# Hand-synchronised two-layer trunk in raw Bass: stick-breaking attention, multi-scale pool mixer and two SwiGLU blocks, with split float32r matmuls

A Trainium2 kernel in raw Bass, reviewed for correctness before it was run.

## The reference

~~~python
import jax, jax.numpy as jnp
from jax import lax
import numpy as np
D_MODEL = 1024
BATCH = 1
SEQ = 512
DEPTH = 2
N_MIXERS = 2
N_HEADS = 16
HEAD_DIM = D_MODEL // N_HEADS
ATTN_WIDTH = N_HEADS * HEAD_DIM
Q_BLOCK = 128
POOL_WINDOWS = (2, 4, 8, 16)
N_POOL_GROUPS = len(POOL_WINDOWS)
POOL_GROUP_DIM = D_MODEL // N_POOL_GROUPS
D_FF = ((8 * D_MODEL // 3 + 255) // 256) * 256
N_ATTN_LAYERS = (DEPTH + 1) // 2
N_POOL_LAYERS = DEPTH // 2
EPS = 1e-6
kernel_name = "stickbreak_pool_interleaved_trunk"
def rmsnorm(x, g):
    xf = x.astype(jnp.float32)
    y = xf * lax.rsqrt(jnp.mean(xf * xf, axis=-1, keepdims=True) + EPS)
    return (y * g.astype(jnp.float32)).astype(x.dtype)
def stick_breaking_attention(h, w_qkv, q_gain, k_gain, w_o):
    B, S, _ = h.shape
    qkv = jnp.einsum('bsd,de->bse', h, w_qkv).reshape(B, S, 3, N_HEADS, HEAD_DIM)
    q = rmsnorm(qkv[:, :, 0], q_gain).transpose(0, 2, 1, 3)
    k = rmsnorm(qkv[:, :, 1], k_gain).transpose(0, 2, 1, 3)
    v = qkv[:, :, 2].transpose(0, 2, 1, 3)
    scale = HEAD_DIM ** -0.5
    n_blocks = S // Q_BLOCK
    q_blocks = q.reshape(B, N_HEADS, n_blocks, Q_BLOCK, HEAD_DIM).transpose(2, 0, 1, 3, 4)
    key_pos = jnp.arange(S)
    def one_block(args):
        q_blk, blk_idx = args
        q_pos = blk_idx * Q_BLOCK + jnp.arange(Q_BLOCK)
        z = jnp.einsum('bhqd,bhkd->bhqk', q_blk, k).astype(jnp.float32) * scale
        mask = key_pos[None, :] < q_pos[:, None]
        log_1m = jnp.where(mask, jax.nn.log_sigmoid(-z), 0.0)
        tail = lax.cumsum(log_1m, axis=3, reverse=True) - log_1m
        a = jnp.where(mask, jnp.exp(jax.nn.log_sigmoid(z) + tail), 0.0)
        return jnp.einsum('bhqk,bhkd->bhqd', a.astype(v.dtype), v)
    o = lax.map(one_block, (q_blocks, jnp.arange(n_blocks)))
    o = o.transpose(1, 3, 0, 2, 4).reshape(B, S, ATTN_WIDTH)
    return jnp.einsum('bse,ed->bsd', o, w_o)
def multiscale_pool_mixer(h, w_grp, scale):
    B, S, D = h.shape
    hf = h.astype(jnp.float32).reshape(B, S, N_POOL_GROUPS, POOL_GROUP_DIM)
    csum = jnp.cumsum(hf, axis=1)
    pos = jnp.arange(S)
    pooled = []
    for g, w in enumerate(POOL_WINDOWS):
        cg = csum[:, :, g]
        lagged = jnp.pad(cg, ((0, 0), (w, 0), (0, 0)))[:, :S]
        count = jnp.minimum(pos + 1, w).astype(jnp.float32)[None, :, None]
        pooled.append((cg - lagged) / count - hf[:, :, g])
    p = jnp.stack(pooled, axis=2).astype(h.dtype)
    y = jnp.einsum('bsgc,gce->bsge', p, w_grp).reshape(B, S, D)
    return y * scale
def swiglu_ffn(h, w_gu, w_down):
    gu = jnp.einsum('bsd,df->bsf', h, w_gu)
    gate, up = gu[..., :D_FF], gu[..., D_FF:]
    return jnp.einsum('bsf,fd->bsd', jax.nn.silu(gate) * up, w_down)
def setup_inputs(seed: int = 0) -> dict:
    key = jax.random.key(seed)
    ks = jax.random.split(key, 12)
    f32 = jnp.float32
    x = jax.random.normal(ks[0], (BATCH, SEQ, D_MODEL), f32)
    mix_norm = 1.0 + 0.02 * jax.random.normal(ks[1], (DEPTH, D_MODEL), f32)
    ffn_norm = 1.0 + 0.02 * jax.random.normal(ks[2], (DEPTH, D_MODEL), f32)
    attn_w_qkv = jax.random.normal(ks[3], (N_ATTN_LAYERS, D_MODEL, 3 * ATTN_WIDTH), f32) * D_MODEL ** -0.5
    attn_q_norm = 1.0 + 0.02 * jax.random.normal(ks[4], (N_ATTN_LAYERS, HEAD_DIM), f32)
    attn_k_norm = 1.0 + 0.02 * jax.random.normal(ks[5], (N_ATTN_LAYERS, HEAD_DIM), f32)
    attn_w_o = jax.random.normal(ks[6], (N_ATTN_LAYERS, ATTN_WIDTH, D_MODEL), f32) * ATTN_WIDTH ** -0.5
    pool_w = jax.random.normal(ks[7], (N_POOL_LAYERS, N_POOL_GROUPS, POOL_GROUP_DIM, POOL_GROUP_DIM), f32) * POOL_GROUP_DIM ** -0.5
    pool_scale = 1.0 + 0.02 * jax.random.normal(ks[8], (N_POOL_LAYERS, D_MODEL), f32)
    ffn_w_gu = jax.random.normal(ks[9], (DEPTH, D_MODEL, 2 * D_FF), f32) * D_MODEL ** -0.5
    ffn_w_down = jax.random.normal(ks[10], (DEPTH, D_FF, D_MODEL), f32) * D_FF ** -0.5
    return {"x": x, "mix_norm": mix_norm, "ffn_norm": ffn_norm,
            "attn_w_qkv": attn_w_qkv, "attn_q_norm": attn_q_norm, "attn_k_norm": attn_k_norm,
            "attn_w_o": attn_w_o, "pool_w": pool_w, "pool_scale": pool_scale,
            "ffn_w_gu": ffn_w_gu, "ffn_w_down": ffn_w_down}
def reference(x, mix_norm, ffn_norm, attn_w_qkv, attn_q_norm, attn_k_norm, attn_w_o,
              pool_w, pool_scale, ffn_w_gu, ffn_w_down):
    for i in range(DEPTH):
        j = i // N_MIXERS
        h = rmsnorm(x, mix_norm[i])
        if i % N_MIXERS == 0:
            x = x + stick_breaking_attention(h, attn_w_qkv[j], attn_q_norm[j], attn_k_norm[j], attn_w_o[j])
        else:
            x = x + multiscale_pool_mixer(h, pool_w[j], pool_scale[j])
        h = rmsnorm(x, ffn_norm[i])
        x = x + swiglu_ffn(h, ffn_w_gu[i], ffn_w_down[i])
    return x
_drawn_inputs = setup_inputs
def setup_inputs(seed=0):
    import zlib
    import numpy as np
    out = dict(_drawn_inputs(seed))
    spreads = {}
    factors = {'mix_norm': 2.856,
     'ffn_norm': 3.239,
     'attn_q_norm': 8.0,
     'attn_k_norm': 8.0,
     'pool_scale': 5.133}
    for name, (base, spread) in spreads.items():
        noise = np.random.default_rng([zlib.crc32(name.encode()), seed]).standard_normal(out[name].shape)
        drawn = base * np.exp(spread * noise) if base else spread * noise
        out[name] = __import__('jax').numpy.asarray(drawn.astype(out[name].dtype))
    for name, factor in factors.items():
        out[name] = (out[name] * factor).astype(out[name].dtype)
    return out
~~~

## The kernel

A first version; none has passed the check yet.

The kernel runs the whole two-layer trunk on one core with activations held transposed, features on partitions. Each float32 operand is split into a rounded float32r high part and a residual, and three matmul passes recover near-float32 products. Weights stream through three slots (load, high part on ScalarE, low part on VectorE, matmul), and attention for one head pair overlaps the projections of the next. The stick-breaking tail is a triangular matmul accumulated onto the scores already in PSUM.

~~~python
from contextlib import ExitStack
import numpy as np
import concourse.bass as bass
from concourse import mybir
F32, F32R, BF16, I32 = mybir.dt.float32, mybir.dt.float32r, mybir.dt.bfloat16, mybir.dt.int32
ALU, ACT = mybir.AluOpType, mybir.ActivationFunctionType
P = 128
D, SEQ, HEADS, HD = 1024, 512, 16, 64
DFF = 2816
EPS = 1e-6
KT = D // P
FT = DFF // P
QB = SEQ // P
PAIRS = HEADS // 2
WINDOWS = (2, 4, 8, 16)
PAD = max(WINDOWS)
UK = 8
DOWN_UNITS = ((0, 8), (8, 16), (16, FT))
MASKED = -1e30
ZOFF = (0, 512, 1024, 896)
ZW = tuple(SEQ - P * i for i in range(QB))
ZCOLS = sum(ZW)
USE_WO = PAIRS
USE_GU = (USE_WO + KT // 2, USE_WO + KT // 2 + FT + KT + 1)
USE_DOWN = (USE_GU[0] + FT, USE_GU[1] + FT)
USE_POOL = USE_DOWN[0] + KT
USE_DOWN2 = (PAIRS, PAIRS + KT)
RES_WO, RES_DOWN, RES_POOL = 0, (KT, 3 * KT), 2 * KT
V_MIX, V_FFN, V_SCALE, V_Q, V_K = 0, 2 * KT, 4 * KT, 5 * KT, 5 * KT + 1
def build(nc, x_in, vec_in, inv_in, wqkv, wo, wgu, wdown, wpool, out):
    ctx = ExitStack()
    def sb(name, shape, dt=F32, where=ctx):
        return where.enter_context(nc.sbuf_tensor(name, shape, dt))
    def sem(name):
        return ctx.enter_context(nc.semaphore(name))
    with ctx:
        X = sb("X", [P, KT, SEQ])
        HH = sb("HH", [P, KT, SEQ], F32R)
        HL = sb("HL", [P, KT, SEQ], F32R)
        RAW = [sb(f"RAW{s}", [P, UK * P]) for s in range(3)]
        WH = [sb(f"WH{s}", [P, UK * P], F32R) for s in range(3)]
        WL = [sb(f"WL{s}", [P, UK * P], F32R) for s in range(3)]
        R = sb("R", [P, SEQ])
        SQ = sb("SQ", [P, SEQ])
        SQSUM = sb("SQSUM", [P, SEQ])
        VEC = sb("VEC", [P, 5 * KT + 2])
        INV = sb("INV", [P, len(WINDOWS), 1, PAD])
        EPSC = sb("EPSC", [P, 1])
        ONES = sb("ONES", [P, P])
        PAIRONES = sb("PAIRONES", [P, P])
        IDENT = sb("IDENT", [P, P])
        IDENTB = sb("IDENTB", [P, P], BF16)
        MASKB = sb("MASKB", [P, P], BF16)
        TRIF = sb("TRIF", [P, P])
        NEGTRI = sb("NEGTRI", [P, P], F32R)
        NEGONES = sb("NEGONES", [P, P], F32R)
        with ExitStack() as start:
            XSQ = sb("XSQ", [P, KT, SEQ], where=start)
            HF0 = sb("HF0", [P, KT, SEQ], where=start)
        with ExitStack() as attn:
            OH = sb("OH", [P, PAIRS, SEQ], F32R, attn)
            OL = sb("OL", [P, PAIRS, SEQ], F32R, attn)
            QKF = [sb(f"{n}F", [P, SEQ], where=attn) for n in "QK"]
            QKH = [sb(f"{n}H", [P, SEQ], F32R, attn) for n in "QK"]
            QKL = [sb(f"{n}L", [P, SEQ], F32R, attn) for n in "QK"]
            VT = sb("VT", [P, SEQ], where=attn)
            VH = sb("VH", [P, QB, 4, HD], F32R, attn)
            VL = sb("VL", [P, QB, 4, HD], F32R, attn)
            RS = sb("RS", [P, SEQ], where=attn)
            E = [sb(f"E{h}", [P, ZCOLS], where=attn) for h in range(2)]
            SP = [sb(f"SP{h}", [P, ZCOLS], where=attn) for h in range(2)]
            AH = [sb(f"AH{h}", [P, ZCOLS], F32R, attn) for h in range(2)]
            AL = [sb(f"AL{h}", [P, ZCOLS], F32R, attn) for h in range(2)]
        with ExitStack() as ffn:
            FH = sb("FH", [P, FT, SEQ], F32R, ffn)
            FL = sb("FL", [P, FT, SEQ], F32R, ffn)
            G = sb("G", [P, SEQ], where=ffn)
            S = sb("S", [P, SEQ], where=ffn)
            U = sb("U", [P, SEQ], where=ffn)
            A = sb("A", [P, SEQ], where=ffn)
        Y = [G, S]
        with ExitStack() as pool_mix:
            HP = sb("HP", [P, KT, PAD + SEQ], where=pool_mix)
            WIN = [sb(f"WIN{i}", [P, 2, PAD + SEQ], where=pool_mix) for i in range(2)]
            WINP = [sb(f"WINP{i}", [P, 2, PAD + SEQ], where=pool_mix) for i in range(2)]
            PD = [sb(f"PD{i}", [P, 2, SEQ], where=pool_mix) for i in range(2)]
            W16 = sb("W16", [P, 2, PAD], where=pool_mix)
        PS = ctx.enter_context(nc.psum_tensor("PS", [P, 8 * 512], F32))
        def bank(b, n=1):
            return PS[:, b * 512:(b + n) * 512]
        Z = [bank(0, 3)[:, 0:ZCOLS], bank(3, 3)[:, 0:ZCOLS]]
        PROJ, MISC = bank(6), bank(7)
        RES = [bank(6), bank(5)]
        GATE, UP = bank(0), bank(1)
        x_loaded = [sem(f"x_loaded{i}") for i in range(4)]
        vec_loaded, inv_loaded = sem("vec_loaded"), sem("inv_loaded")
        raw_full = [sem(f"raw_full{s}") for s in range(3)]
        hi_ready = [sem(f"hi_ready{s}") for s in range(3)]
        lo_ready = [sem(f"lo_ready{s}") for s in range(3)]
        unit_done = [sem(f"unit_done{s}") for s in range(3)]
        stored = [sem(f"stored{i}") for i in range(2)]
        made, const_ready, tri_ready, vzero = sem("made"), sem("const_ready"), sem("tri_ready"), sem("vzero")
        eps_ready, gain_ready, ones_ready = sem("eps_ready"), sem("gain_ready"), sem("ones_ready")
        xsq_done, stats_done, ln_done, r_ready = sem("xsq_done"), sem("stats_done"), sem("ln_done"), sem("r_ready")
        hf_done, hh_done, hl_done = sem("hf_done"), sem("hh_done"), sem("hl_done")
        sq_zero, sq_one, sqsum_done = sem("sq_zero"), sem("sq_one"), sem("sqsum_done")
        resid_done = sem("resid_done")
        proj_copied, qksq_done, norm_done = sem("proj_copied"), sem("qksq_done"), sem("norm_done")
        rs_done, qkn_done, qkh_done, qkl_done = sem("rs_done"), sem("qkn_done"), sem("qkh_done"), sem("qkl_done")
        misc_read = sem("misc_read")
        vt_done, vh_done = sem("vt_done"), sem("vh_done")
        z_done, abs_done, exp_done, l_done = sem("z_done"), sem("abs_done"), sem("exp_done"), sem("l_done")
        sp_done, sph_done, spl_done, tail_done = sem("sp_done"), sem("sph_done"), sem("spl_done"), sem("tail_done")
        prob_done, ph_done, pl_done = sem("prob_done"), sem("ph_done"), sem("pl_done")
        o_done, oh_done = sem("o_done"), sem("oh_done")
        g_done, s_done, u_done, a_done = sem("g_done"), sem("s_done"), sem("u_done"), sem("a_done")
        fh_done, fl_done = sem("fh_done"), sem("fl_done")
        hp_done, padz, win_done, winp_done = sem("hp_done"), sem("padz"), sem("win_done"), sem("winp_done")
        pd_done, pdh_done, pdl_done, pool_done = sem("pd_done"), sem("pdh_done"), sem("pdl_done"), sem("pool_done")
        block = ctx.enter_context(nc.Block())
        @block.sync
        def _(sp):
            def load(slot, use, src, tiles=UK):
                if not (isinstance(use, int) and use == 0):
                    sp.wait_ge(lo_ready[slot], use)
                sp.dma_start(RAW[slot][:, 0:tiles * P], src).then_inc(raw_full[slot], 16)
            sp.dma_start(VEC[:], vec_in).then_inc(vec_loaded, 16)
            for i in range(4):
                sp.dma_start(X[:, 2 * i:2 * i + 2, :], x_in[:, 2 * i:2 * i + 2, :]).then_inc(x_loaded[i], 16)
            for j in range(3):
                load(j, 0, wqkv[0, j])
            sp.dma_start(INV[:], inv_in).then_inc(inv_loaded, 16)
            with sp.Fori(1, PAIRS) as n:
                for j in range(3):
                    load(j, n, wqkv[n, j])
            with sp.Fori(0, KT // 2) as i:
                for j in range(2):
                    load(j, i + USE_WO, wo[i, j])
            for layer in range(2):
                with sp.Fori(0, FT) as f:
                    for j in range(2):
                        load(j, f + USE_GU[layer], wgu[layer, f, j])
                with sp.Fori(0, KT) as c:
                    for j, (k0, k1) in enumerate(DOWN_UNITS):
                        use = c + (USE_DOWN2[layer] if j == 2 else USE_DOWN[layer])
                        load(j, use, wdown[layer, c, :, k0 * P:k1 * P], k1 - k0)
                if layer == 0:
                    for j in range(2):
                        load(j, USE_POOL, wpool[j])
            with sp.Fori(0, KT // 2) as i:
                for j in range(2):
                    sp.wait_ge(resid_done, 2 * i + (RES_DOWN[1] + j + 1))
                    sp.dma_start(out[:, 2 * i + j, :], Y[j][:]).then_inc(stored[j], 16)
            for j in range(2):
                sp.wait_ge(stored[j], 16 * (KT // 2))
        @block.gpsimd
        def _(pool):
            nc.gpsimd.memset(IDENT[:], 0.0).then_inc(made, 1)
            nc.gpsimd.memset(IDENTB[:], 0.0).then_inc(made, 1)
            nc.gpsimd.memset(MASKB[:], MASKED).then_inc(made, 1)
            nc.gpsimd.memset(TRIF[:], -1.0).then_inc(made, 1)
            nc.gpsimd.memset(PAIRONES[:], 0.0).then_inc(made, 1)
            pool.wait_ge(made, 5)
            for t in (IDENT, IDENTB):
                nc.gpsimd.affine_select(out=t[:], in_=t[:], compare_op=ALU.not_equal, fill=1.0, base=0,
                                        pattern=[[-1, P]], channel_multiplier=1).then_inc(const_ready, 1)
            nc.gpsimd.affine_select(out=MASKB[:], in_=MASKB[:], compare_op=ALU.is_ge, fill=0.0, base=0,
                                    pattern=[[-1, P]], channel_multiplier=1).then_inc(const_ready, 1)
            nc.gpsimd.affine_select(out=TRIF[:], in_=TRIF[:], compare_op=ALU.is_ge, fill=0.0, base=0,
                                    pattern=[[-1, P]], channel_multiplier=1).then_inc(const_ready, 1)
            for h in range(2):
                pool.wait_ge(const_ready, 4 + h)
                nc.gpsimd.memset(PAIRONES[h * HD:(h + 1) * HD, h * HD:(h + 1) * HD], 1.0).then_inc(const_ready, 1)
            pool.wait_ge(hl_done, KT)
            nc.gpsimd.memset(VH[:].bitcast(F32), 0.0).then_inc(vzero, 1)
            nc.gpsimd.memset(VL[:].bitcast(F32), 0.0).then_inc(vzero, 1)
            def qk_square(n, j):
                pool.wait_ge(proj_copied, 3 * n + (j + 1))
                if not (isinstance(n, int) and 2 * n + j == 0):
                    pool.wait_ge(norm_done, 2 * n + j)
                nc.gpsimd.tensor_tensor(SQ[:], QKF[j][:], QKF[j][:], ALU.mult).then_inc(qksq_done, 1)
            def qk_lo(n, j):
                pool.wait_ge(qkh_done, 2 * n + (j + 1))
                nc.gpsimd.tensor_tensor(QKL[j][:], QKF[j][:], QKH[j][:].bitcast(F32), ALU.subtract)\
                    .then_inc(qkl_done, 1)
            def qk_lane(n):
                qk_square(n, 0)
                qk_square(n, 1)
                qk_lo(n, 0)
                qk_lo(n, 1)
            qk_lane(0)
            with pool.Fori(1, PAIRS) as n:
                qk_lane(n)
            def square_sum(round_, first, tiles):
                if round_ == 0:
                    pool.wait_ge(norm_done, 2 * PAIRS)
                else:
                    pool.wait_ge(stats_done, round_ + 1)
                nc.gpsimd.memset(SQSUM[:], 0.0).then_inc(sq_zero, 1)
                pool.wait_ge(sq_zero, round_ + 1)
                with pool.Fori(0, tiles) as c:
                    pool.wait_ge(resid_done, c + (first + 1))
                    pool.wait_ge(vec_loaded, 16)
                    nc.gpsimd.tensor_tensor(SQ[:], X[:, c, :], X[:, c, :], ALU.mult).then_inc(sq_one, 1)
                    pool.wait_ge(sq_one, c + (KT * round_ + 1))
                    nc.gpsimd.tensor_tensor(SQSUM[:], SQSUM[:], SQ[:], ALU.add).then_inc(sqsum_done, 1)
            def ffn_mul(layer):
                with pool.Fori(0, FT) as f:
                    pool.wait_ge(s_done, f + (FT * layer + 1))
                    pool.wait_ge(u_done, f + (FT * layer + 1))
                    nc.gpsimd.tensor_tensor(A[:], U[:], S[:], ALU.mult).then_inc(a_done, 1)
            square_sum(0, RES_WO, KT)
            ffn_mul(0)
            square_sum(1, RES_DOWN[0], KT)
            pool.wait_ge(unit_done[2], USE_DOWN2[0] + KT)
            for t in (HP, *WIN, *WINP):
                nc.gpsimd.memset(t[:, :, 0:PAD], 0.0).then_inc(padz, 1)
            pool.wait_ge(padz, 5)
            g = len(WINDOWS) - 1
            pool.wait_ge(hp_done, 2)
            src = HP[:, 2 * g:2 * g + 2, :]
            for lv in range(g + 1):
                if lv:
                    pool.wait_ge(winp_done, lv)
                sh = 1 << lv
                nc.gpsimd.tensor_tensor(WINP[lv % 2][:, :, PAD:], src[:, :, PAD:], src[:, :, PAD - sh:PAD + SEQ - sh],
                                        ALU.add).then_inc(winp_done, 1)
                src = WINP[lv % 2]
            square_sum(2, RES_POOL, KT)
            ffn_mul(1)
        @block.scalar
        def _(act):
            def hi(slot, use):
                act.wait_ge(raw_full[slot], 16 * use + 16)
                if not (isinstance(use, int) and use == 0):
                    act.wait_ge(unit_done[slot], use)
                nc.scalar.activation(WH[slot][:], RAW[slot][:], ACT.Copy).then_inc(hi_ready[slot], 1)
            def inverse_rms(src, n, round_):
                act.wait_ge(stats_done, round_ + 1)
                nc.scalar.activation(R[:], src, ACT.Ln, bias=EPSC[:], scale=1.0 / n).then_inc(ln_done, 1)
                act.wait_ge(ln_done, round_ + 1)
                nc.scalar.activation(R[:], R[:], ACT.Exp, scale=-0.5).then_inc(r_ready, 1)
            nc.scalar.preload_act_table_set("natural_log_exp_and_others")
            act.wait_ge(eps_ready, 1)
            for k in range(KT):
                act.wait_ge(x_loaded[k // 2], 16)
                nc.scalar.activation(XSQ[:, k, :], X[:, k, :], ACT.Square).then_inc(xsq_done, 1)
            act.wait_ge(const_ready, 6)
            nc.scalar.activation(NEGTRI[:], TRIF[:], ACT.Copy).then_inc(tri_ready, 1)
            hi(0, 0)
            inverse_rms(bank(0), D, 0)
            for k in range(KT):
                act.wait_ge(hf_done, k + 1)
                nc.scalar.activation(HH[:, k, :], HF0[:, k, :], ACT.Copy).then_inc(hh_done, 1)
            hi(1, 0)
            hi(2, 0)
            def copy_qk(n, j):
                act.wait_ge(unit_done[j], n + 1)
                if not isinstance(n, int):
                    act.wait_ge(qkl_done, 2 * n + (j - 1))
                nc.scalar.activation(QKF[j][:], PROJ, ACT.Copy).then_inc(proj_copied, 1)
            def copy_v(n):
                act.wait_ge(unit_done[2], n + 1)
                if isinstance(n, int):
                    act.wait_ge(vzero, 2)
                nc.scalar.activation(VT[:], PROJ, ACT.Copy).then_inc(proj_copied, 1)
            def qk_rms(n, j):
                act.wait_ge(norm_done, 2 * n + (j + 1))
                if not (isinstance(n, int) and 2 * n + j == 0):
                    act.wait_ge(qkn_done, 2 * n + j)
                nc.scalar.activation(RS[:], MISC, ACT.Ln, bias=EPSC[:], scale=1.0 / HD).then_inc(misc_read, 1)
                act.wait_ge(misc_read, j + 1 if isinstance(n, int) else 4 * n + j)
                nc.scalar.activation(RS[:], RS[:], ACT.Exp, scale=-0.5).then_inc(rs_done, 1)
            def qk_hi(n, j):
                act.wait_ge(qkn_done, 2 * n + (j + 1))
                nc.scalar.activation(QKH[j][:], QKF[j][:], ACT.Copy).then_inc(qkh_done, 1)
            copy_qk(0, 0)
            hi(0, 1)
            copy_qk(0, 1)
            qk_rms(0, 0)
            qk_hi(0, 0)
            copy_v(0)
            qk_rms(0, 1)
            qk_hi(0, 1)
            def softplus_parts(a, h):
                act.wait_ge(abs_done, 2 * a + (h + 1))
                nc.scalar.activation(E[h][:], E[h][:], ACT.Exp, scale=-1.0).then_inc(exp_done, 1)
                act.wait_ge(exp_done, 2 * a + (h + 1))
                nc.scalar.activation(E[h][:], E[h][:], ACT.Ln, bias=1.0).then_inc(l_done, 1)
            def v_hi(a):
                act.wait_ge(vt_done, a + 1)
                nc.scalar.activation(VH[:, :, 0:4:3, :], MISC.rearrange("p (b h d) -> p b h d", b=QB, h=2),
                                     ACT.Copy).then_inc(vh_done, 1)
            def probs(a, h):
                act.wait_ge(tail_done, 2 * a + (h + 1))
                nc.scalar.activation(E[h][:], Z[h], ACT.Exp).then_inc(prob_done, 1)
            def o_hi(a):
                act.wait_ge(o_done, a + 1)
                act.wait_ge(vec_loaded, 16)
                nc.scalar.activation(OH[:, a, :], MISC, ACT.Copy).then_inc(oh_done, 1)
            with act.Fori(0, PAIRS - 1) as a:
                n = a + 1
                hi(1, n)
                softplus_parts(a, 0)
                softplus_parts(a, 1)
                hi(2, n)
                copy_qk(n, 0)
                v_hi(a)
                hi(0, n + 1)
                copy_qk(n, 1)
                qk_rms(n, 0)
                probs(a, 0)
                qk_hi(n, 0)
                probs(a, 1)
                qk_rms(n, 1)
                qk_hi(n, 1)
                copy_v(n)
                o_hi(a)
            a = PAIRS - 1
            hi(1, USE_WO)
            softplus_parts(a, 0)
            softplus_parts(a, 1)
            v_hi(a)
            probs(a, 0)
            probs(a, 1)
            o_hi(a)
            def next_hi(c, first, gains):
                act.wait_ge(resid_done, c + (first + 1))
                act.wait_ge(vec_loaded, 16)
                nc.scalar.activation(HH[:, c, :], X[:, c, :], ACT.Copy, scale=VEC[:, bass.ds(gains + c, 1)])\
                    .then_inc(hh_done, 1)
            def wo_pair(i, prepared=False):
                if not prepared:
                    hi(1, i + USE_WO)
                hi(0, i + (USE_WO + 1))
                next_hi(2 * i, RES_WO, V_FFN)
                next_hi(2 * i + 1, RES_WO, V_FFN)
            wo_pair(0, prepared=True)
            with act.Fori(1, KT // 2) as i:
                wo_pair(i)
            def f_hi(layer, f):
                act.wait_ge(a_done, f + (FT * layer + 1))
                act.wait_ge(vec_loaded, 16)
                nc.scalar.activation(FH[:, f, :], A[:], ACT.Copy).then_inc(fh_done, 1)
            def gate_up(layer, f):
                hi(1, f + USE_GU[layer])
                if not (isinstance(f, int) and f == 0):
                    f_hi(layer, f - 1)
                if isinstance(f, int):
                    inverse_rms(MISC, D, layer * 2 + 1)
                act.wait_ge(g_done, f + (FT * layer + 1))
                nc.scalar.activation(S[:], G[:], ACT.Silu).then_inc(s_done, 1)
                hi(0, f + (USE_GU[layer] + 1))
            def ffn(layer):
                gate_up(layer, 0)
                with act.Fori(1, FT) as f:
                    gate_up(layer, f)
                f_hi(layer, FT - 1)
                def down(c, last=False):
                    hi(1, c + USE_DOWN[layer])
                    hi(2, c + USE_DOWN2[layer])
                    if not last:
                        hi(0, c + (USE_DOWN[layer] + 1))
                with act.Fori(0, KT - layer) as c:
                    down(c)
                if layer == 1:
                    down(KT - 1, last=True)
            ffn(0)
            hi(1, USE_POOL)
            inverse_rms(MISC, D, 2)
            for g in range(len(WINDOWS)):
                act.wait_ge(pd_done, g + 1)
                nc.scalar.activation(HH[:, 2 * g:2 * g + 2, :], PD[g % 2][:], ACT.Copy).then_inc(pdh_done, 1)
                if g:
                    for c in (2 * g - 2, 2 * g - 1):
                        act.wait_ge(pool_done, 2 * g)
                        next_hi(c, RES_POOL, V_FFN + KT)
            hi(0, USE_POOL + 1)
            for c in (KT - 2, KT - 1):
                act.wait_ge(unit_done[1], USE_POOL + 1)
                next_hi(c, RES_POOL, V_FFN + KT)
            ffn(1)
        @block.vector
        def _(dve):
            def lo(slot, use):
                dve.wait_ge(hi_ready[slot], use + 1)
                nc.vector.tensor_tensor(WL[slot][:], RAW[slot][:], WH[slot][:].bitcast(F32), ALU.subtract)\
                    .then_inc(lo_ready[slot], 1)
            nc.vector.memset(EPSC[:], EPS).then_inc(eps_ready, 1)
            nc.vector.memset(ONES[:], 1.0).then_inc(ones_ready, 1)
            nc.vector.memset(NEGONES[:].bitcast(F32), -1.0).then_inc(tri_ready, 1)
            dve.wait_ge(vec_loaded, 16)
            nc.vector.tensor_scalar(VEC[:, V_Q:V_Q + 1], VEC[:, V_Q:V_Q + 1], HD ** -0.5, None, ALU.mult)\
                .then_inc(gain_ready, 1)
            lo(0, 0)
            dve.wait_ge(r_ready, 1)
            def start_hi(k):
                nc.vector.scalar_tensor_tensor(HF0[:, k, :], X[:, k, :], VEC[:, V_MIX + k:V_MIX + k + 1], R[:],
                                               ALU.mult, ALU.mult).then_inc(hf_done, 1)
            def start_lo(k):
                dve.wait_ge(hh_done, k + 1)
                nc.vector.tensor_tensor(HL[:, k, :], HF0[:, k, :], HH[:, k, :].bitcast(F32), ALU.subtract)\
                    .then_inc(hl_done, 1)
            start_hi(0)
            for k in range(1, KT):
                start_hi(k)
                start_lo(k - 1)
            start_lo(KT - 1)
            lo(1, 0)
            lo(2, 0)
            lo(0, 1)
            def qk_norm(n, j):
                dve.wait_ge(rs_done, 2 * n + (j + 1))
                dve.wait_ge(gain_ready, 1)
                nc.vector.scalar_tensor_tensor(QKF[j][:], QKF[j][:], VEC[:, V_Q + j:V_Q + j + 1], RS[:],
                                               ALU.mult, ALU.mult).then_inc(qkn_done, 1)
            qk_norm(0, 0)
            qk_norm(0, 1)
            def score_abs(a, h):
                dve.wait_ge(z_done, 2 * a + (h + 1))
                nc.vector.tensor_scalar(E[h][:].bitcast(I32), Z[h].bitcast(I32), 0x7FFFFFFF, None, ALU.bitwise_and)\
                    .then_inc(abs_done, 1)
            def softplus(a, h):
                dve.wait_ge(l_done, 2 * a + (h + 1))
                nc.vector.scalar_tensor_tensor(SP[h][:], Z[h], 0.0, E[h][:], ALU.max, ALU.add).then_inc(sp_done, 1)
                dve.wait_ge(sp_done, 2 * a + (h + 1))
                nc.vector.tensor_copy(AH[h][:], SP[h][:]).then_inc(sph_done, 1)
                dve.wait_ge(sph_done, 2 * a + (h + 1))
                nc.vector.tensor_tensor(AL[h][:], SP[h][:], AH[h][:].bitcast(F32), ALU.subtract).then_inc(spl_done, 1)
            def v_lo(a):
                dve.wait_ge(vh_done, a + 1)
                nc.vector.tensor_tensor(VL[:, :, 0:4:3, :], MISC.rearrange("p (b h d) -> p b h d", b=QB, h=2),
                                        VH[:, :, 0:4:3, :].bitcast(F32), ALU.subtract).then_inc(misc_read, 1)
            def probs_split(a, h):
                dve.wait_ge(prob_done, 2 * a + (h + 1))
                nc.vector.tensor_copy(AH[h][:], E[h][:]).then_inc(ph_done, 1)
                dve.wait_ge(ph_done, 2 * a + (h + 1))
                nc.vector.tensor_tensor(AL[h][:], E[h][:], AH[h][:].bitcast(F32), ALU.subtract).then_inc(pl_done, 1)
            def o_lo(a):
                dve.wait_ge(oh_done, a + 1)
                nc.vector.tensor_tensor(OL[:, a, :], MISC, OH[:, a, :].bitcast(F32), ALU.subtract)\
                    .then_inc(misc_read, 1)
            with dve.Fori(0, PAIRS - 1) as a:
                n = a + 1
                lo(1, n)
                score_abs(a, 0)
                score_abs(a, 1)
                softplus(a, 0)
                softplus(a, 1)
                lo(2, n)
                v_lo(a)
                lo(0, n + 1)
                qk_norm(n, 0)
                probs_split(a, 0)
                probs_split(a, 1)
                qk_norm(n, 1)
                o_lo(a)
            a = PAIRS - 1
            lo(1, USE_WO)
            score_abs(a, 0)
            score_abs(a, 1)
            softplus(a, 0)
            softplus(a, 1)
            v_lo(a)
            probs_split(a, 0)
            probs_split(a, 1)
            o_lo(a)
            def residual(c, first, done_sem, done, bank_):
                dve.wait_ge(done_sem, done)
                nc.vector.tensor_tensor(X[:, c, :], RES[bank_], X[:, c, :], ALU.add).then_inc(resid_done, 1)
            def next_lo(c, before, gains):
                dve.wait_ge(hh_done, c + (before + 1))
                nc.vector.scalar_tensor_tensor(HL[:, c, :], X[:, c, :], VEC[:, bass.ds(gains + c, 1)],
                                               HH[:, c, :].bitcast(F32), ALU.mult, ALU.subtract).then_inc(hl_done, 1)
            def wo_pair(i, prepared=False):
                if not prepared:
                    lo(1, i + USE_WO)
                residual(2 * i, RES_WO, unit_done[0], i + (USE_WO + 1), 0)
                lo(0, i + (USE_WO + 1))
                next_lo(2 * i, KT, V_FFN)
                residual(2 * i + 1, RES_WO, unit_done[1], i + (USE_WO + 1), 1)
                next_lo(2 * i + 1, KT, V_FFN)
            wo_pair(0, prepared=True)
            with dve.Fori(1, KT // 2) as i:
                wo_pair(i)
            def f_lo(layer, f):
                dve.wait_ge(fh_done, f + (FT * layer + 1))
                nc.vector.tensor_tensor(FL[:, f, :], A[:], FH[:, f, :].bitcast(F32), ALU.subtract).then_inc(fl_done, 1)
            def gate_up(layer, f):
                lo(1, f + USE_GU[layer])
                if not (isinstance(f, int) and f == 0):
                    f_lo(layer, f - 1)
                if isinstance(f, int):
                    dve.wait_ge(r_ready, layer * 2 + 2)
                dve.wait_ge(unit_done[0], f + (USE_GU[layer] + 1))
                nc.vector.tensor_tensor(G[:], GATE, R[:], ALU.mult).then_inc(g_done, 1)
                lo(0, f + (USE_GU[layer] + 1))
                dve.wait_ge(unit_done[1], f + (USE_GU[layer] + 1))
                nc.vector.tensor_tensor(U[:], UP, R[:], ALU.mult).then_inc(u_done, 1)
            def ffn(layer):
                gate_up(layer, 0)
                with dve.Fori(1, FT) as f:
                    gate_up(layer, f)
                f_lo(layer, FT - 1)
                def down(c, j, last=False):
                    lo(1, c + USE_DOWN[layer])
                    lo(2, c + USE_DOWN2[layer])
                    if not last:
                        lo(0, c + (USE_DOWN[layer] + 1))
                    done = c + (USE_DOWN2[layer] + 1)
                    if layer == 0:
                        residual(c, RES_DOWN[0], unit_done[2], done, j)
                    else:
                        if not (isinstance(c, int) and c == j):
                            dve.wait_ge(stored[j], (c - j) * 8)
                        dve.wait_ge(unit_done[2], done)
                        nc.vector.tensor_tensor(Y[j][:], RES[j], X[:, c, :], ALU.add).then_inc(resid_done, 1)
                if layer == 0:
                    with dve.Fori(0, KT // 2) as i:
                        for j in range(2):
                            down(2 * i + j, j)
                else:
                    for j in range(2):
                        down(j, j)
                    with dve.Fori(1, KT // 2 - 1) as i:
                        for j in range(2):
                            down(2 * i + j, j)
                    for j in range(2):
                        down(KT - 2 + j, j, last=j == 1)
            ffn(0)
            lo(1, USE_POOL)
            dve.wait_ge(r_ready, 3)
            dve.wait_ge(padz, 5)
            for k in (KT - 2, KT - 1, *range(KT - 2)):
                nc.vector.scalar_tensor_tensor(HP[:, k, PAD:], X[:, k, :], VEC[:, V_MIX + KT + k:V_MIX + KT + k + 1],
                                               R[:], ALU.mult, ALU.mult).then_inc(hp_done, 1)
            wins = 0
            dve.wait_ge(inv_loaded, 16)
            dve.wait_ge(hp_done, KT)
            def pool_residual(g):
                for c in (2 * g, 2 * g + 1):
                    j = c % 2
                    if g < len(WINDOWS) - 1:
                        dve.wait_ge(pool_done, c + 1)
                    else:
                        dve.wait_ge(unit_done[j], USE_POOL + 1)
                    nc.vector.scalar_tensor_tensor(X[:, c, :], RES[j], VEC[:, V_SCALE + c:V_SCALE + c + 1], X[:, c, :],
                                                   ALU.mult, ALU.add).then_inc(resid_done, 1)
            for g, w in enumerate(WINDOWS):
                h = HP[:, 2 * g:2 * g + 2, :]
                src = h
                if g < len(WINDOWS) - 1:
                    for lv in range(g + 1):
                        sh = 1 << lv
                        if wins:
                            dve.wait_ge(win_done, wins)
                        nc.vector.tensor_tensor(WIN[lv % 2][:, :, PAD:], src[:, :, PAD:],
                                                src[:, :, PAD - sh:PAD + SEQ - sh], ALU.add).then_inc(win_done, 1)
                        src = WIN[lv % 2]
                        wins += 1
                else:
                    dve.wait_ge(winp_done, g + 1)
                    src = WINP[g % 2]
                dve.wait_ge(win_done, wins)
                nc.vector.scalar_tensor_tensor(PD[g % 2][:], src[:, :, PAD:], 1.0 / w, h[:, :, PAD:],
                                               ALU.mult, ALU.subtract).then_inc(win_done, 1)
                nc.vector.tensor_tensor(W16[:], src[:, :, PAD:2 * PAD], INV[:, g].to_broadcast([P, 2, PAD]), ALU.mult)\
                    .then_inc(win_done, 1)
                wins += 2
                dve.wait_ge(win_done, wins)
                nc.vector.tensor_tensor(PD[g % 2][:, :, 0:PAD], W16[:], h[:, :, PAD:2 * PAD], ALU.subtract)\
                    .then_inc(pd_done, 1)
                if g:
                    pool_residual(g - 1)
                dve.wait_ge(pdh_done, g + 1)
                nc.vector.tensor_tensor(HL[:, 2 * g:2 * g + 2, :], PD[g % 2][:], HH[:, 2 * g:2 * g + 2, :].bitcast(F32),
                                        ALU.subtract).then_inc(pdl_done, 1)
                if g:
                    for c in (2 * g - 2, 2 * g - 1):
                        next_lo(c, 2 * KT, V_FFN + KT)
            pool_residual(len(WINDOWS) - 1)
            lo(0, USE_POOL + 1)
            for c in (KT - 2, KT - 1):
                next_lo(c, 2 * KT, V_FFN + KT)
            ffn(1)
        @block.tensor
        def _(pe):
            def passes(out_, wh, wl, xh, xl, start, stop=False, check=False):
                nc.tensor.matmul(out_, wh, xh, start=start, stop=False, skip_group_check=check)
                nc.tensor.matmul(out_, wh, xl, start=False, stop=False, skip_group_check=check)
                return nc.tensor.matmul(out_, wl, xh, start=False, stop=stop, skip_group_check=check)
            def unit(slot, use, out_, xh, xl, x0=0, tiles=UK, first=True, last=True, step=None, w0=0):
                pe.wait_ge(lo_ready[slot], use + 1)
                for k in range(tiles):
                    if step is not None:
                        pe.wait_ge(hl_done, step + k + 1)
                    w = slice((w0 + k) * P, (w0 + k + 1) * P)
                    mm = passes(out_, WH[slot][:, w], WL[slot][:, w], xh[:, x0 + k, :], xl[:, x0 + k, :],
                                first and k == 0, last and k == tiles - 1)
                return mm
            pe.wait_ge(ones_ready, 1)
            pe.wait_ge(const_ready, 6)
            for k in range(KT):
                pe.wait_ge(xsq_done, k + 1)
                mm = nc.tensor.matmul(bank(0), ONES[:], XSQ[:, k, :], start=k == 0, stop=k == KT - 1)
            mm.then_inc(stats_done, 1)
            def project(n, j, step=None):
                if not (isinstance(n, int) and 3 * n + j == 0):
                    pe.wait_ge(proj_copied, 3 * n + j)
                unit(j, n, PROJ, HH, HL, step=step).then_inc(unit_done[j], 1)
            def qk_sums(n, j):
                pe.wait_ge(qksq_done, 2 * n + (j + 1))
                if not isinstance(n, int):
                    pe.wait_ge(misc_read, 4 * n + (j - 1))
                elif j:
                    pe.wait_ge(misc_read, 1)
                nc.tensor.matmul(MISC, PAIRONES[:], SQ[:], start=True, stop=True).then_inc(norm_done, 1)
            project(0, 0, step=0)
            project(0, 1)
            qk_sums(0, 0)
            project(0, 2)
            qk_sums(0, 1)
            pe.wait_ge(tri_ready, 2)
            pe.wait_ge(vzero, 2)
            def scores(a):
                pe.wait_ge(qkl_done, 2 * a + 2)
                for h in range(2):
                    hp = slice(h * HD, (h + 1) * HD)
                    for i in range(QB):
                        passes(Z[h][:, ZOFF[i]:ZOFF[i] + ZW[i]], QKH[1][hp, i * P:(i + 1) * P],
                               QKL[1][hp, i * P:(i + 1) * P], QKH[0][hp, i * P:], QKL[0][hp, i * P:],
                               start=i < 3, check=True)
                for h in range(2):
                    for i in range(QB):
                        mm = nc.tensor.matmul(Z[h][:, ZOFF[i]:ZOFF[i] + P], IDENTB[:], MASKB[:], start=False,
                                              stop=True, skip_group_check=True)
                    mm.then_inc(z_done, 1)
            def turn_v(a):
                pe.wait_ge(proj_copied, 3 * a + 3)
                pe.wait_ge(misc_read, 4 * a + 2)
                for b in range(QB):
                    mm = nc.tensor.transpose(MISC[:, b * P:(b + 1) * P], VT[:, b * P:(b + 1) * P], IDENT[:])
                mm.then_inc(vt_done, 1)
            def tails(a, h):
                pe.wait_ge(spl_done, 2 * a + (h + 1))
                for part in (AH[h], AL[h]):
                    for i in range(QB):
                        for j in range(i, QB):
                            mm = nc.tensor.matmul(Z[h][:, ZOFF[i] + (j - i) * P:ZOFF[i] + ZW[i]],
                                                  NEGTRI[:] if i == j else NEGONES[:],
                                                  part[:, ZOFF[j]:ZOFF[j] + ZW[j]],
                                                  start=False, stop=True, skip_group_check=True)
                mm.then_inc(tail_done, 1)
            def mix_values(a, read):
                pe.wait_ge(misc_read, read)
                for h in range(2):
                    pe.wait_ge(pl_done, 2 * a + (h + 1))
                    vh = VH[:, :, 2 * h:2 * h + 2, :].rearrange("p b h d -> p b (h d)")
                    vl = VL[:, :, 2 * h:2 * h + 2, :].rearrange("p b h d -> p b (h d)")
                    for i in range(QB):
                        z = slice(ZOFF[i], ZOFF[i] + ZW[i])
                        mm = passes(MISC[:, i * P:], vh[:, i, :], vl[:, i, :], AH[h][:, z], AL[h][:, z],
                                    start=h == 0 and i == 0, stop=h == 1 and i == QB - 1)
                mm.then_inc(o_done, 1)
            with pe.Fori(0, PAIRS - 1) as a:
                n = a + 1
                scores(a)
                project(n, 0)
                turn_v(a)
                project(n, 1)
                qk_sums(n, 0)
                tails(a, 0)
                tails(a, 1)
                qk_sums(n, 1)
                project(n, 2)
                mix_values(a, 4 * a + 5)
            a = PAIRS - 1
            scores(a)
            turn_v(a)
            pe.wait_ge(proj_copied, 3 * PAIRS)
            unit(0, USE_WO, RES[0], OH, OL, tiles=KT - 1, last=False)
            tails(a, 0)
            tails(a, 1)
            mix_values(a, 4 * a + 3)
            pe.wait_ge(misc_read, 4 * PAIRS)
            unit(0, USE_WO, RES[0], OH, OL, x0=KT - 1, tiles=1, first=False, w0=KT - 1).then_inc(unit_done[0], 1)
            unit(1, USE_WO, RES[1], OH, OL).then_inc(unit_done[1], 1)
            with pe.Fori(1, KT // 2) as i:
                for j in range(2):
                    pe.wait_ge(resid_done, 2 * i + (j - 1))
                    unit(j, i + USE_WO, RES[j], OH, OL).then_inc(unit_done[j], 1)
            def sum_squares():
                nc.tensor.matmul(MISC, ONES[:], SQSUM[:], start=True, stop=True).then_inc(stats_done, 1)
            def gate_up(layer, f):
                first = isinstance(f, int)
                if not (first and layer == 0):
                    pe.wait_ge(g_done, f + FT * layer)
                unit(0, f + USE_GU[layer], GATE, HH, HL, step=KT * (layer + 1) if first else None)\
                    .then_inc(unit_done[0], 1)
                if first:
                    pe.wait_ge(sqsum_done, KT * (2 * layer + 1))
                    sum_squares()
                if not (first and layer == 0):
                    pe.wait_ge(u_done, f + FT * layer)
                unit(1, f + USE_GU[layer], UP, HH, HL).then_inc(unit_done[1], 1)
            def ffn(layer):
                gate_up(layer, 0)
                with pe.Fori(1, FT) as f:
                    gate_up(layer, f)
                with pe.Fori(0, KT // 2) as i:
                    for j in range(2):
                        c = 2 * i + j
                        pe.wait_ge(resid_done, c + (RES_DOWN[layer] - 1))
                        for u, (k0, k1) in enumerate(DOWN_UNITS):
                            pe.wait_ge(fl_done, FT * layer + k1)
                            use = c + (USE_DOWN2[layer] if u == 2 else USE_DOWN[layer])
                            unit(u, use, RES[j], FH, FL, x0=k0, tiles=k1 - k0, first=u == 0, last=u == 2)\
                                .then_inc(unit_done[u], 1)
            ffn(0)
            pe.wait_ge(sqsum_done, 2 * KT)
            sum_squares()
            for g in range(len(WINDOWS)):
                pe.wait_ge(pdl_done, g + 1)
                for j in range(2):
                    pe.wait_ge(resid_done, RES_POOL + 2 * g + j - 1)
                    mm = unit(j, USE_POOL, RES[j], HH, HL, x0=2 * g, tiles=2, w0=2 * g)
                    mm.then_inc(pool_done if g < len(WINDOWS) - 1 else unit_done[j], 1)
            ffn(1)
def kernel(x, mix_norm, ffn_norm, attn_w_qkv, attn_q_norm, attn_k_norm, attn_w_o,
           pool_w, pool_scale, ffn_w_gu, ffn_w_down):
    import concourse.bacc as bacc
    from concourse.bass_utils import run_bass_kernel_spmd
    def tiles(v):
        return np.asarray(v).reshape(-1, P).T
    arrays = {
        "x": np.asarray(x).reshape(SEQ, KT, P).transpose(2, 1, 0),
        "vectors": np.concatenate([tiles(mix_norm), tiles(ffn_norm), tiles(pool_scale),
                                   tiles([np.asarray(attn_q_norm)] * 2), tiles([np.asarray(attn_k_norm)] * 2)], 1),
        "inverse_counts": np.broadcast_to(
            np.array([[[1.0 / min(t + 1, w) for t in range(PAD)]] for w in WINDOWS], np.float32),
            (P, len(WINDOWS), 1, PAD)),
        "w_qkv": np.asarray(attn_w_qkv).reshape(KT, P, 3, PAIRS, P).transpose(3, 2, 1, 0, 4)
                   .reshape(PAIRS, 3, P, UK * P),
        "w_o": np.asarray(attn_w_o).reshape(KT, P, KT, P).transpose(2, 1, 0, 3).reshape(KT // 2, 2, P, UK * P),
        "w_gu": np.asarray(ffn_w_gu).reshape(2, KT, P, 2, FT, P).transpose(0, 4, 3, 2, 1, 5)
                  .reshape(2, FT, 2, P, UK * P),
        "w_down": np.asarray(ffn_w_down).reshape(2, FT, P, KT, P).transpose(0, 3, 2, 1, 4)
                    .reshape(2, KT, P, FT * P),
        "w_pool": np.asarray(pool_w).reshape(4, 2, P, 2, P).transpose(3, 2, 0, 1, 4).reshape(2, P, UK * P),
    }
    nc = bacc.Bacc("TRN2", target_bir_lowering=False, num_devices=1)
    args, ins = [], {}
    for name, a in arrays.items():
        ins[f"in_{name}"] = np.ascontiguousarray(a)
        args.append(nc.dram_tensor(f"in_{name}", ins[f"in_{name}"].shape, F32, kind="ExternalInput").ap())
    out = nc.dram_tensor("out_y", (P, KT, SEQ), F32, kind="ExternalOutput").ap()
    build(nc, *args, out)
    r = run_bass_kernel_spmd(nc, [ins], core_ids=[0])
    y = np.asarray(r.results[0]["out_y"])
    return y.transpose(2, 1, 0).reshape(1, SEQ, D)
~~~

## The check

The check is the build for the chip, then a run in the instruction-level simulator with its race detector on. The run must end, and the outputs must be finite and agree with the reference within bounds. The ways it can end:

A. it passes
B. a data race: two accesses to the same memory (SBUF, PSUM or DRAM) that nothing orders, a PSUM bank conflict among them
C. a semaphore race: a wait that different increments can meet, or an increment or clear that is not ordered with a wait and can change what the wait sees
D. deadlock or hang: instructions wait on each other for ever, whether the build finds the cycle, the simulator stops, or the run times out
E. NaN or inf turns up in an output or on the way
F. wrong values: finite, but they differ from the reference by more than the check allows
G. a read of memory that was never written or still holds another tile's data, or an access out of bounds
H. the build refuses the kernel: no space, an operand or instruction that the hardware rules do not allow, or a check of the builder such as low-precision accumulation
I. the chip stops the program with an error

## The review, before the run

**Weight slots.** `load` waits `lo_ready[slot] >= use`, `hi` waits `raw_full` and `unit_done[slot] >= use`, `lo` waits `hi_ready`, and `unit` waits `lo_ready >= use + 1`.
- Slots 0 and 1 take uses 0–7 (qkv), 8–11 (wo), 12–33 (gate/up), 34–41 (down), 42 (pool), 43–64 and 65–72.
- Slot 2 takes 0–7, 8–15 and 16–23.
- The prefetches `hi(0, n + 1)`, `hi(0, i + (USE_WO + 1))` and `hi(0, c + (USE_DOWN[layer] + 1))` land on the next phase's first use. Only the last is skipped. DVE and SP follow the same order, so no cycle appears.
- The pool phase signals `pool_done` for three groups and `unit_done[j]` once, which keeps the slot count right.

**MISC (bank 7).** `misc_read` is raised by two engines, so it needs care.
- Before trip `a` it is 4a+2. Then `v_lo` gives 4a+3, the two `Ln` reads give 4a+4 and 4a+5, and `o_lo` gives 4a+6.
- PE waits 4a+2, 4a+3, 4a+4 and 4a+5 in that order. Each increment depends on the previous wait, so none can stand in for another.
- The tail uses 31 and 32, which match `4 * a + 3` and `4 * PAIRS`.

**Z banks.** Block 3 shares its bank with block 1 (`ZOFF` 896). `start=i < 3` lets block 1 clear the whole bank's bits, and block 3 then overwrites its untouched columns. This agrees with the Trainium skill's page "PSUM — Partial Sum Buffer". Tails accumulate because nothing clears banks 0–5 in between. `spl_done`, `tail_done` and `pl_done` order DVE, ACT and PE on each head's three banks. The two heads use disjoint banks.

**Attention trip.** `copy_qk` waits `qkl_done >= 2n + j - 1`, exactly the previous low part. `qk_hi` overwrites QKH only after `abs_done`, hence after the scores. AH is rewritten only after `tail_done`. VH follows `vt_done`, which follows the previous value mix. PE, ACT, DVE and Pool orders were followed through one trip and the last pair without a circular wait.

**Overlaid SBUF.** The base is about 94 KiB and the largest overlay 96 KiB, so it fits. OH/OL lie over XSQ/HF0. FH/FL lie over the attention buffers. The pool tensors (41 KiB) lie inside FH. The reuse is ordered by `unit_done`, by `padz` after `unit_done[2] >= 16`, and by `a_done`.

**FFN and output.** A is rewritten after `s_done` and `u_done`, which follow `f_hi` and `f_lo` on their engines. `resid_done` runs 8, 16, 24, 32 and matches `RES_DOWN` and `RES_POOL`. Y reuse waits `stored[j] >= 16i`.

**Pool mixer.** Window doubling by shifts 1, 2, 4, 8 fits the 16-column zero pad. All five pads are cleared. The first 16 columns use the exact counts.

**Layouts and numerics.**
- The weight transposes match the reference. NEGTRI is -1 for k' ≥ k, and MASKB masks k ≥ q.
- Masked scores of -1e30 give softplus 0 and probability 0.
- The dropped low×low term is negligible, although scores have a spread near 64.
- `0x7FFFFFFF` in `bitwise_and` is a raw pattern in bit-vector mode, so |z| is right if the builder keeps the integer.

**Least trust.** In `square_sum`, the SQ write of trip c+1 follows the add that reads SQ in trip c with no semaphore between them. The SQSUM chain relies on `sq_one` of a later Pool instruction. Each Pool core works in order on its own 16 partitions, so no other core's data is involved, and `sq_one` from the newer multiply implies the older add is done. A detector stricter than in-order completion would object here and at A.

The second doubt is builder rules: `memset` through `bitcast(F32)` on float32r matmul operands, the slice `0:4:3`, and the partial-bank `stop` in `mix_values`. No rule shown forbids them.

Chances: A 0.54, B 0.12, C 0.03, D 0.04, E 0.02, F 0.09, G 0.03, H 0.12, I 0.01.

Forecast: A

## The result

The version failed with a data race.

~~~text
RaceCondition: Single-core race (core 0)
WRITE(SQ) without proper synchronization with prior op READ(SQ) which is Pool instruction #53, but this WRITE is only synchronized with Pool instructions through #52.
Prior Instruction I-325 :  PL TensorTensor wait:S[sq_one]>=R[Pool_tmp_313] out=[dt.float32@SQSUM_set:[[512, 128], [1, 512]]] in=[dt.float32@SQSUM_set:[[512, 128], [1, 512]], dt.float32@SQ_set:[[512, 128], [1, 512]]] op=AluOpType.add  update:S[sqsum_done]++1
Current Instruction I-317 :  PL TensorTensor out=[dt.float32@SQ_set:[[512, 128], [1, 512]]] in=[dt.float32@X_set:R[Pool_tmp_322][[4096, 128], [1, 512]], dt.float32@X_set:R[Pool_tmp_322][[4096, 128], [1, 512]]] op=AluOpType.mult  update:S[sq_one]++1
~~~

## The repair

A later version passed the same check. Against the failing version:

~~~diff
--- before.py
+++ after.py
@@ -88,6 +88,10 @@
         PS = ctx.enter_context(nc.psum_tensor("PS", [P, 8 * 512], F32))
         def bank(b, n=1):
             return PS[:, b * 512:(b + n) * 512]
+        def ref_order(row):
+            return row.rearrange("p (r b) -> p b r", b=QB)
+        def by_block(row):
+            return row.rearrange("p (b r) -> p b r", b=QB)
         Z = [bank(0, 3)[:, 0:ZCOLS], bank(3, 3)[:, 0:ZCOLS]]
         PROJ, MISC = bank(6), bank(7)
         RES = [bank(6), bank(5)]
@@ -103,7 +107,7 @@
         eps_ready, gain_ready, ones_ready = sem("eps_ready"), sem("gain_ready"), sem("ones_ready")
         xsq_done, stats_done, ln_done, r_ready = sem("xsq_done"), sem("stats_done"), sem("ln_done"), sem("r_ready")
         hf_done, hh_done, hl_done = sem("hf_done"), sem("hh_done"), sem("hl_done")
-        sq_zero, sq_one, sqsum_done = sem("sq_zero"), sem("sq_one"), sem("sqsum_done")
+        sq_one, sqsum_done = sem("sq_one"), sem("sqsum_done")
         resid_done = sem("resid_done")
         proj_copied, qksq_done, norm_done = sem("proj_copied"), sem("qksq_done"), sem("norm_done")
         rs_done, qkn_done, qkh_done, qkl_done = sem("rs_done"), sem("qkn_done"), sem("qkh_done"), sem("qkl_done")
@@ -147,12 +151,6 @@
                 if layer == 0:
                     for j in range(2):
                         load(j, USE_POOL, wpool[j])
-            with sp.Fori(0, KT // 2) as i:
-                for j in range(2):
-                    sp.wait_ge(resid_done, 2 * i + (RES_DOWN[1] + j + 1))
-                    sp.dma_start(out[:, 2 * i + j, :], Y[j][:]).then_inc(stored[j], 16)
-            for j in range(2):
-                sp.wait_ge(stored[j], 16 * (KT // 2))
         @block.gpsimd
         def _(pool):
             nc.gpsimd.memset(IDENT[:], 0.0).then_inc(made, 1)
@@ -196,9 +194,9 @@
                     pool.wait_ge(norm_done, 2 * PAIRS)
                 else:
                     pool.wait_ge(stats_done, round_ + 1)
-                nc.gpsimd.memset(SQSUM[:], 0.0).then_inc(sq_zero, 1)
-                pool.wait_ge(sq_zero, round_ + 1)
+                nc.gpsimd.memset(SQSUM[:], 0.0).then_inc(sqsum_done, 1)
                 with pool.Fori(0, tiles) as c:
+                    pool.wait_ge(sqsum_done, c + ((KT + 1) * round_ + 1))
                     pool.wait_ge(resid_done, c + (first + 1))
                     pool.wait_ge(vec_loaded, 16)
                     nc.gpsimd.tensor_tensor(SQ[:], X[:, c, :], X[:, c, :], ALU.mult).then_inc(sq_one, 1)
@@ -297,7 +295,7 @@
             def o_hi(a):
                 act.wait_ge(o_done, a + 1)
                 act.wait_ge(vec_loaded, 16)
-                nc.scalar.activation(OH[:, a, :], MISC, ACT.Copy).then_inc(oh_done, 1)
+                nc.scalar.activation(ref_order(OH[:, a, :]), by_block(MISC), ACT.Copy).then_inc(oh_done, 1)
             with act.Fori(0, PAIRS - 1) as a:
                 n = a + 1
                 hi(1, n)
@@ -361,10 +359,22 @@
                     hi(2, c + USE_DOWN2[layer])
                     if not last:
                         hi(0, c + (USE_DOWN[layer] + 1))
-                with act.Fori(0, KT - layer) as c:
-                    down(c)
-                if layer == 1:
-                    down(KT - 1, last=True)
+                def store(c, j):
+                    act.wait_ge(resid_done, c + (RES_DOWN[1] + 1))
+                    act.dma_start(out[:, c, :], Y[j][:]).then_inc(stored[j], 16)
+                if layer == 0:
+                    with act.Fori(0, KT) as c:
+                        down(c)
+                else:
+                    with act.Fori(0, KT // 2 - 1) as i:
+                        for j in range(2):
+                            down(2 * i + j)
+                            store(2 * i + j, j)
+                    for j in range(2):
+                        down(KT - 2 + j, last=j == 1)
+                        store(KT - 2 + j, j)
+                    for j in range(2):
+                        act.wait_ge(stored[j], 16 * (KT // 2))
             ffn(0)
             hi(1, USE_POOL)
             inverse_rms(MISC, D, 2)
@@ -438,7 +448,8 @@
                 nc.vector.tensor_tensor(AL[h][:], E[h][:], AH[h][:].bitcast(F32), ALU.subtract).then_inc(pl_done, 1)
             def o_lo(a):
                 dve.wait_ge(oh_done, a + 1)
-                nc.vector.tensor_tensor(OL[:, a, :], MISC, OH[:, a, :].bitcast(F32), ALU.subtract)\
+                nc.vector.tensor_tensor(ref_order(OL[:, a, :]), by_block(MISC), ref_order(OH[:, a, :].bitcast(F32)),
+                                        ALU.subtract)\
                     .then_inc(misc_read, 1)
             with dve.Fori(0, PAIRS - 1) as a:
                 n = a + 1
@@ -698,7 +709,7 @@
                 unit(0, f + USE_GU[layer], GATE, HH, HL, step=KT * (layer + 1) if first else None)\
                     .then_inc(unit_done[0], 1)
                 if first:
-                    pe.wait_ge(sqsum_done, KT * (2 * layer + 1))
+                    pe.wait_ge(sqsum_done, (KT + 1) * (2 * layer + 1))
                     sum_squares()
                 if not (first and layer == 0):
                     pe.wait_ge(u_done, f + FT * layer)
@@ -717,7 +728,7 @@
                             unit(u, use, RES[j], FH, FL, x0=k0, tiles=k1 - k0, first=u == 0, last=u == 2)\
                                 .then_inc(unit_done[u], 1)
             ffn(0)
-            pe.wait_ge(sqsum_done, 2 * KT)
+            pe.wait_ge(sqsum_done, 2 * (KT + 1))
             sum_squares()
             for g in range(len(WINDOWS)):
                 pe.wait_ge(pdl_done, g + 1)
~~~

## Which parts matter

Each of these was run through the same check:

- only the part of the repair at lines 199 to 202 (from `nc.gpsimd.memset(SQSUM[:], 0.0).then_inc(sq_zero, 1)`) of the failing version: failed with a data race ("RaceCondition: Single-core race (core 0) / READ(SQSUM) without proper synchronization with prior op WRITE(SQSUM) which is Pool instruction #67, but this READ is only synchronized with Pool instructions through #65. / Prior Instruction I-325 :  PL TensorTensor wait:S[sq_one]>=R[Pool_tmp_312] out=[dt.float32@SQSUM_set:[[512, 128], [1, 512]]] in=[dt.float32@SQSUM_set:[[512, 128], [1, 512]], dt.float32@SQ_set:[[512, 128], [1, 512]]] op=AluOpType.add  update:S[sqsum_done]++1")
- the repair without its part at lines 106 to 155 (from `sq_zero, sq_one, sqsum_done = sem("sq_zero"), sem("sq_one"), sem("sqsu`) of the failing version: failed with a semaphore race ("SemaphoreRace: DVE (I-1486) waits for semaphore $118 stored0 >= 48, which can be met by Activation (I-910) (incremented it to 48) and also by SP (I-229) (incremented it to 64): on hardware the wait may pass after either.")
- the repair without its part at lines 300 to 367 (from `nc.scalar.activation(OH[:, a, :], MISC, ACT.Copy).then_inc(oh_done, 1)`) of the failing version: deadlocked ("DeadlockException: Deadlock detected! / simulate(): machine quiescent with 40 timeline(s) still parked — deadlock: /   core 0 I-1363: parked on SemWait { wait: SyncWait { sync_type: semaphore, id: 118, ant_name: Some("stored0"), wait_mode: sem_ge_reg, wait_value: None, wait_reg: Some("DVE_tmp_1360") }, receive_overhead_ns: 11 }")
- the repair without its part at lines 441 to 441 (from `nc.vector.tensor_tensor(OL[:, a, :], MISC, OH[:, a, :].bitcast(F32), A`) of the failing version: gave wrong values ("output 0 (1, 512, 1024): relative error 1.381e+00 (under 2e-2 is asked for); farthest at (0, 3, 199): -73.014404296875 for 36.45384216308594")
- the repair without its part at lines 701 to 720 (from `pe.wait_ge(sqsum_done, KT * (2 * layer + 1))`) of the failing version: failed with a data race ("RaceCondition: Single-core race (core 0) / READ(SQSUM) without proper synchronization with prior op WRITE(SQSUM) which is Pool instruction #67, but this READ is only synchronized with Pool instructions through #65. / Prior Instruction I-296 :  PL TensorTensor wait:S[sq_one]>=R[Pool_tmp_283] out=[dt.float32@SQSUM_set:[[512, 128], [1, 512]]] in=[dt.float32@SQSUM_set:[[512, 128], [1, 512]], dt.float32@SQ_set:[[512, 128], [1, 512]]] op=AluOpType.add  update:S[sqsum_done]++1")
- only the part of the repair at lines 91 to 91 (from `Z = [bank(0, 3)[:, 0:ZCOLS], bank(3, 3)[:, 0:ZCOLS]]`) of the failing version: failed with a data race, as before

## Why

**The fault.** `square_sum` uses one SQ buffer for every trip:

- `nc.gpsimd.tensor_tensor(SQ[:], X[:, c, :], X[:, c, :], ALU.mult).then_inc(sq_one, 1)`
- `pool.wait_ge(sq_one, c + (KT * round_ + 1))`
- `nc.gpsimd.tensor_tensor(SQSUM[:], SQSUM[:], SQ[:], ALU.add).then_inc(sqsum_done, 1)`

The next trip's multiply overwrites SQ. Before it Pool waits only for `resid_done` and `vec_loaded`. The add raises `sqsum_done`, but only the tensor engine waits on that.

**The numbers.** Two partial runs name #67 as the add left unordered and #65 as the last instruction covered. With the memset counted in `sqsum_done`, the old wait of `KT * (2 * layer + 1)` = 8 is met by the memset and seven adds. So #65 is the add of trip 6 and #67 the add of trip 7. At two instructions a trip, #53 is the add of trip 0 and #52 its multiply. The failing message is therefore trip 1's multiply against trip 0's add: Pool has waited for #52 through `sq_one`, never for #53.

**What removes it.** Two changes belong together.

- The memset now raises `sqsum_done`, and each trip begins with `pool.wait_ge(sqsum_done, c + ((KT + 1) * round_ + 1))`. The multiply follows the previous add, or the memset on trip 0. This is a real ordering edge, not a silenced check. It also orders successive adds on SQSUM and makes `sq_zero` needless.
- Each round now adds 9 to `sqsum_done`, so the tensor engine must wait for 9, 18 and 27. Without the changes to these two tensor-engine waits, the run fails with a race on SQSUM.

Applying only the Pool part gives that same SQSUM race and no longer the SQ one. A repair of the race alone would be the Pool part plus both tensor-engine waits (not run by itself).

**What has nothing to do with the race.** The rest serves two later faults.

- *Row order.* The reference's `o.transpose(1, 3, 0, 2, 4).reshape(B, S, ATTN_WIDTH)` puts row r of block b at 4r + b. The failing version stores `MISC` into `OH` in natural order, 128b + r. `ref_order` and `by_block` make the move. Leaving `o_lo` unrepaired makes OL equal to MISC minus OH at the same position, so OH + OL is again in natural order; that run gave relative error 1.381. The failing version's own values were not run past the race. The helper functions alone change nothing.
- *Stores.* In SP's code the second-layer down loads come before the stores. In DVE's code the `stored[j]` wait of `down(2)` comes before the `lo(1, …)` of `down(3)`. At c = 4, slot 1 has use 69, so SP waits for `lo_ready[1]` >= 69, which that later `lo` would raise. DVE stands at `stored[0]` >= 16, which SP's later store would raise. Each waits for the other (by the code; not run). The repair issues the stores from ACT inside its down loop.

The two runs around the stores do not show that cycle. Without the ACT part nobody stores, so DVE parks on `stored0`. With SP's stores kept beside ACT's, two engines raise `stored0` and the semaphore race follows.

**Not settled.** No run shows whether the SQSUM chain between adds would have been reported by itself.

## On a chip

Probably only the checker objects to the SQ reuse. The Trainium skill's page "GPSIMD Engine Reference" says that each Pool core starts the next instruction after finishing its own share of the last, and warns of reads from partitions another core wrote; here each core overwrites only its own 16 partitions of SQ. No measurement shown covers this write-after-read case.

## The review in hindsight

The review put its least trust in the right place: "the SQ write of trip c+1 follows the add that reads SQ in trip c with no semaphore between them". It then answered the doubt with "Each Pool core works in order on its own 16 partitions", granted that "A detector stricter than in-order completion would object here", and gave A 0.54 against B 0.12. The first is an argument about the chip, while the check includes a race detector. The kernel orders Pool against Pool by semaphore elsewhere: `made`, `const_ready`, `sq_zero` and `sq_one` are all waited for by Pool itself. A search for waiters on `sqsum_done` finds only the tensor engine, so the missing edge was visible. The review's companion worry about A was unfounded: `ffn_mul` is unchanged in the version that passed.

Two further steps fell short. "DVE and SP follow the same order, so no cycle appears" was not carried into the output loop, where SP's stores stand after loads that need DVE to move on. "The weight transposes match the reference" checked the weights but not `o.transpose(1, 3, 0, 2, 4)`, which puts the row within the block ahead of the block index. Working out one row index, 4r + b against 128b + r, would have shown that the attention output was in the wrong order.

## What to carry to other kernels

For every scratch buffer reused in a loop, find the semaphore raised by each last reader and check that the next writer waits on it, or on an increment that cannot come before it, even when both run on the same engine (there an explicit drain between the two serves as well). If an increment is added to a semaphore, recompute every wait on it over all rounds. Check reshapes after a transpose with a concrete index that is neither the first nor the last, and check that a store another engine waits for does not sit behind loads that need that engine to advance.
